# A change to a kernel

A Trainium2 kernel in Tile. Each change is traced through the code before it is run; then its result is given, and at the end why.

## The inputs

From the reference program:

~~~python
D_MODEL = 1024
BATCH = 1
SEQ = 256
DEPTH = 2
PLE_DIM = 256
N_EVEN = (DEPTH + 1) // 2
N_ODD = DEPTH // 2
DA_HEADS = 4
DA_HEAD_DIM = 64
DA_V_DIM = 2 * DA_HEAD_DIM
DA_QK_WIDTH = DA_HEADS * 2 * DA_HEAD_DIM
DA_WIDTH = DA_HEADS * DA_V_DIM
ROPE_THETA = 500000.0
ROT_DIM = DA_HEAD_DIM // 4
Q_BLOCK = 128
SC_WIDTH = 512
SC_WIDTH_CONV = 3
EVEN_IN_WIDTH = 3 * DA_QK_WIDTH // 2 * 2 // 2 * 0 + DA_QK_WIDTH * 2 + DA_WIDTH + 3 * SC_WIDTH
GM_WIDTH = D_MODEL
GM_GROUPS = 8
GM_GROUP_CH = GM_WIDTH // GM_GROUPS
GM_CHUNK = 128
D_FF = 2816
N_EXPERTS = 8
TOP_K = 2
MOE_BLOCK = 256
RMS_EPS = 1e-6
LN_EPS = 1e-5
HEAD_DIM = 64
D_MIX = D_MODEL
N_MIXERS = 4
N_GROUP_HEADS = D_MIX // (N_MIXERS * HEAD_DIM)
QB = 128
NEG = -1e30
TINY = 1e-30
BIG = 1e9
SWA_HEADS = N_GROUP_HEADS
SWA_KV_HEADS = 2
SWA_WINDOW = 128
MLA_HEADS = N_GROUP_HEADS
MLA_Q_RANK = 3 * D_MODEL // 16
MLA_KV_RANK = D_MODEL // 8
MLA_NOPE = 64
MLA_ROPE = 32
MLA_V = 64
ROPE_THETA_2 = 10000.0
NSA_CMP_LEN = 32
def setup_inputs(seed=0):
    out = dict(first_inputs(seed))
    for name, value in second_inputs(seed + 1).items():
        if name != "x":
            out[name + "_2"] = value
    return out
def setup_inputs(seed=0):
    import zlib
    import numpy as np
    out = dict(_drawn_inputs(seed))
    spreads = {}
    factors = {'ln_ple': 3.44,
     'c_ln_b': 4.944,
     'norm_mix_g_2': 8.0,
     'norm_mlp_g_2': 4.542,
     'b_ada_2': 2.674,
     'swa_sinks_2': 28.112,
     'mla_q_norm_g_2': 8.0,
     'mla_kv_norm_g_2': 8.0,
     'nsa_cmp_pos_k_2': 8.0,
     'nsa_cmp_pos_v_2': 31.15,
     'nsa_cmp_k_w1_2': 4.334,
     'nsa_cmp_k_w2_2': 4.198,
     'final_norm_g_2': 8.293}
    for name, (base, spread) in spreads.items():
        noise = np.random.default_rng([zlib.crc32(name.encode()), seed]).standard_normal(out[name].shape)
        drawn = base * np.exp(spread * noise) if base else spread * noise
        out[name] = jnp.asarray(drawn.astype(out[name].dtype))
    for name, factor in factors.items():
        out[name] = (out[name] * factor).astype(out[name].dtype)
    return out
~~~

## The kernel

This version passes the check below. Parts that the changes do not touch are left out, as marked.

~~~python
import contextlib
import math
import concourse.bass as bass
import concourse.tile as tile
from concourse import mybir
F32 = mybir.dt.float32
F32R = mybir.dt.float32r
BF = mybir.dt.bfloat16
I32 = mybir.dt.int32
U32 = mybir.dt.uint32
AF = mybir.ActivationFunctionType
OP = mybir.AluOpType
AX = mybir.AxisListType
PSUM = bass.MemoryType.PSUM
T = 256
# ... lines 16 to 139 left out
class Prog:
# ... lines 141 to 147 left out
    def pool(self, name, bufs=1, **k):
# ... lines 149 to 151 left out
    def psum(self, tag, name, shape=(128, 512), dt=F32):
        if tag not in self.banks:
            tag = "ac"
# ... lines 155 to 158 left out
    def ac(self, name, shape=(128, 512), dt=F32):
        return self.psum("ac", name, shape, dt)
# ... lines 161 to 164 left out
    def after(self, *ins):
        with contextlib.ExitStack() as st:
            for i in ins:
                st.enter_context(self.tc.issue_after(i.ins))
            yield
    def add(self, gen, follows=False):
# ... lines 171 to 200 left out
        self.at = []
# ... lines 202 to 251 left out
    def half(self, raw):
# ... lines 253 to 255 left out
        with self.after(*self.hold):
            self.halved = (nc.scalar.activation(hi, raw, AF.Copy),
# ... lines 258 to 296 left out
    def hilo(self, hi, lo, src):
        self.nc.scalar.activation(hi, src, AF.Copy)
# ... lines 299 to 313 left out
    def mmT(self, ps, w, x, j, nk=KD, start=True, m=128):
# ... lines 315 to 318 left out
        for k in range(nk):
            for p, q in ((whi, xhi), (whi, xlo), (wlo, xhi)):
                nc.tensor.matmul(ps, p[:, k, j:j + m], q[:, k, :], start=start and n == 0, stop=n == 3 * nk - 1,
                                 skip_group_check=True)
                n += 1
    def mmX(self, ps, x, w, tb, c0=0, nc_=256):
# ... lines 325 to 328 left out
        t = slice(128 * tb, 128 * tb + 128)
        for k in range(KD):
            for p, q in ((xhi, whi), (xhi, wlo), (xlo, whi)):
                nc.tensor.matmul(ps, p[:, k, t], q[:, k, c0:c0 + nc_], start=n == 0, stop=n == 3 * KD - 1,
                                 skip_group_check=True)
                n += 1
    def mmT2(self, pss, w, x, cs, shared=True, m=(128, 128)):
# ... lines 336 to 338 left out
        for k in range(KD):
            for n, (ps, c) in enumerate(zip(pss, cs)):
                for i, (p, q) in enumerate(((whi, xhi), (wlo, xhi), (whi, xlo))):
                    nc.tensor.matmul(ps, p[:, k, c:c + m[n]], q[:, k, :], start=k == i == 0 and not (n and shared),
                                     stop=k == KD - 1 and i == 2, skip_group_check=True)
    def mmX2(self, ps, x, w):
# ... lines 345 to 347 left out
        for k in range(KD):
            for b in range(2):
                t = slice(128 * b, 128 * b + 128)
                for i, (p, q) in enumerate(((xhi, whi), (xhi, wlo), (xlo, whi))):
                    nc.tensor.matmul(ps[:, b], p[:, k, t], q[:, k], start=k == i == 0 and not b,
                                     stop=k == KD - 1 and i == 2, skip_group_check=True)
    def xt(self, name, n=T):
        return self.p_x.tile([128, KD, n], F32R, tag="X", name=name)
    def out_pair(self, i, h):
# ... lines 357 to 359 left out
        ps = self.ac("oTp", (128, 2, 2, 128))
        for j in range(2):
            nc.vector.tensor_scalar(hg[:, j], h[:, j], g[:, 2 * i + j:2 * i + j + 1], None, op0=OP.mult)
            for b in range(2):
                nc.tensor.transpose(ps[:, b, j], hg[:, j, 128 * b:128 * b + 128], self.ident)
# ... lines 365 to 464 left out
    def spread(self, rc):
        nc = self.nc
        dg = self.p_s.tile([128, 2, 128], F32, tag="diag", name="diag")
        ps = self.psum("st", "rsp", (128, T))
        for b in range(2):
            d = nc.vector.tensor_scalar(dg[:, b], self.ident, rc[:, b:b + 1], None, op0=OP.mult)
            nc.tensor.matmul(ps[:, 128 * b:128 * b + 128], self.ones, dg[:, b], start=True, stop=True)
        r = self.p_s.tile([128, T], F32, tag="nr", name="nr", bufs=2)
        a = nc.scalar.activation(r, ps, AF.Copy)
# ... lines 474 to 478 left out
    def finish(self, i, ps, gate=None):
# ... lines 480 to 503 left out
    def ffn(self, nf, up, dkey, nxt, gate=None):
        acc = [self.ac(f"y{i}", (128, 2, T)) for i in range(4)]
        G = {}
        def down(f):
# ... lines 508 to 513 left out
            for dt in range(KD):
                ps = acc[dt // 2][:, dt % 2]
                n = 0
                for k in range(2):
                    for p, q in ((whi, ghi), (whi, glo), (wlo, ghi)):
                        self.nc.tensor.matmul(ps, p[:, k, 128 * dt:128 * dt + 128], q[:, k, :],
                                              start=f == 0 and n == 0 and dt % 2 == 0, stop=last and n == 5,
                                              skip_group_check=True)
# ... lines 522 to 533 left out
        ghi = self.p_ph.tile([128, 2, T], F32R, tag="ghi", name="ghi", bufs=2)
        glo = self.p_ph.tile([128, 2, T], F32R, tag="glo", name="glo", bufs=2)
        return ghi, glo
    def setup(self):
        nc, a = self.nc, self.a
        self.p_c = self.pool("const")
        self.home(self.pool("raw", 2 * self.nraw), self.nraw)
        self.p_hi = self.pool("hi", 2 * self.look + 2)
        self.p_lo = self.pool("lo", 2 * self.look + 2)
        for pool, tag in ((self.p_hi, "hi"), (self.p_lo, "lo")):
            self.home(pool, self.look + 1, tag, lambda i: self.i_get > self.i_three + 1 and i < self.i_raw2 - 6)
            self.homes[-1]["all"] = self.look + 1
        self.p_s = self.pool("small", 2)
        self.p_x = self.pool("x", 4)
        self.pm = self.pool("pm", 1, space=PSUM)
    def setup2(self):
        nc, a, c = self.nc, self.a, self.p_c
        self.hT = c.tile([128, KD, T], F32, name="hT")
        for i in range(4):
            nc.sync.dma_start(self.hT[:, 2 * i:2 * i + 2], a["xT"][:, 2 * i:2 * i + 2])
        self.sv = c.tile([128, 224], F32, name="sv_sb")
        nc.scalar.dma_start(self.sv, a["vec"])
        self._load(nc.scalar)
        self.svo = dict(VEC)
        self.bada = self.sv[:, 128:224]
        self.fill()
        self.ones = c.tile([128, 128], F32, name="ones")
        nc.vector.memset(self.ones, 1.0)
        self.eps_rms = c.tile([128, 1], F32, name="eps_rms")
        nc.vector.memset(self.eps_rms, RMS_EPS)
        t = self.p_ph.tile([128, 1], F32, name="t0")
        nc.scalar.activation(t, self.eps_rms, AF.Identity)
        self.eps_ln = c.tile([128, 1], F32, name="eps_ln")
        nc.vector.memset(self.eps_ln, LN_EPS)
        jp = self.p_ph.tile([128, 128], F32, name="jp")
        nc.gpsimd.iota(jp, pattern=[[-1, 128]], base=0, channel_multiplier=1, allow_small_or_imprecise_dtypes=True)
        self.ident = c.tile([128, 128], F32, name="ident")
        nc.vector.tensor_scalar(self.ident, jp, 0.0, None, op0=OP.is_equal)
        self.identr = c.tile([128, 128], F32R, name="identr")
        nc.vector.tensor_scalar(self.identr, jp, 0.0, None, op0=OP.is_equal)
        self.begin_x(self.col("ln_mix", 0))
        hl, last = [], ()
        for i in range(4):
            with self.after(*last):
                last = self.prep_x(i, self.hT[:, 2 * i:2 * i + 2])
            if i < 2:
                with self.after(*last):
                    hl.append(self.half(self.raws[0][i]))
                last = self.halved
        with self.after(*last):
            self._split(hl)
            self.pump()
        with self.after(*self.halved):
            for i in range(4):
                last = self.prep_r(i, self.hT[:, 2 * i:2 * i + 2], False)
        self.first = last
    def tables(self):
        nc, c = self.nc, self.p_c
        dn = c.tile([128, 384], F32, name="dn")
        nc.gpsimd.iota(dn[:, :128], pattern=[[-1, 128]], base=0, channel_multiplier=1,
                       allow_small_or_imprecise_dtypes=True)
        nc.gpsimd.iota(dn[:, 128:], pattern=[[-1, 256]], base=128, channel_multiplier=1,
                       allow_small_or_imprecise_dtypes=True)
        self.dn = dn
        self.mb = c.tile([128, 384], F32, name="mb")
        nc.vector.tensor_scalar(self.mb, dn, 0.0, -BIG, op0=OP.is_lt, op1=OP.mult)
        nc.vector.tensor_sub(dn, dn, self.mb)
    def col(self, nm, l=0, n=8):
        o = self.svo[nm] + l * n
        return self.sv[:, o:o + n]
    def late_consts(self):
        nc, c = self.nc, self.p_c
        self.dsw = c.tile([128, 384], F32, name="dsw")
        nc.vector.tensor_scalar(self.dsw, self.dn, 128.0, BIG, op0=OP.is_ge, op1=OP.mult)
        nc.vector.tensor_add(self.dsw, self.dsw, self.dn)
        self.dcm = c.tile([128, 2, 16], F32, name="dcm")
        nc.gpsimd.iota(self.dcm, pattern=[[128, 2], [-16, 16]], base=-31, channel_multiplier=1,
                       allow_small_or_imprecise_dtypes=True)
        t = c.tile([128, 2, 16], F32, name="dcm_t")
        nc.vector.tensor_scalar(t, self.dcm, 0.0, BIG, op0=OP.is_lt, op1=OP.mult)
        self.cval = c.tile([128, 2], F32, name="cval")
        nc.vector.tensor_scalar(self.cval, self.dcm[:, :, 0], 0.0, None, op0=OP.is_ge)
        nc.vector.tensor_add(self.dcm, self.dcm, t)
        self.sinks = c.tile([128, 8], F32, name="sinks")
        s = self.a["swa_sinks_2"]
        nc.scalar.dma_start(self.sinks, bass.AP(tensor=s.tensor, offset=s.offset, ap=[[0, 128], [1, 8]]))
        self.qsc = c.tile([128, 6], F32, name="qsc")
        for s0 in range(3):
            for h in range(4):
                nc.gpsimd.memset(self.qsc[64 * (h % 2):64 * (h % 2) + 64, 2 * s0 + h // 2:2 * s0 + h // 2 + 1],
                                 0.125 / SLOPES[3 * h + s0])
        pi = c.tile([128, 2], F32, name="posb")
        nc.gpsimd.iota(pi, pattern=[[128, 2]], base=0, channel_multiplier=1, allow_small_or_imprecise_dtypes=True)
        self.ropeB = self.rope_tables(pi, FREQ_B, "B")
    def rope_tables(self, pos, freqs, nm):
        nc, c = self.nc, self.p_c
        n = len(freqs)
        fr = self.p_s.tile([128, n], F32, tag="rfr", name="rfr", bufs=1)
        for i, f in enumerate(freqs):
            nc.gpsimd.memset(fr[:, i:i + 1], f)
        ang = self.p_s.tile([128, 2, 16], F32, tag="rang", name="rang", bufs=1)[:, :, :n]
        k = self.p_s.tile([128, 2, 16], F32, tag="rk", name="rk", bufs=1)[:, :, :n]
        ki = self.p_s.tile([128, 2, 16], I32, tag="rki", name="rki", bufs=1)[:, :, :n]
        for b in range(2):
            nc.vector.tensor_scalar(ang[:, b], fr, pos[:, b:b + 1], None, op0=OP.mult)
        nc.vector.tensor_scalar(ki, ang, 1.0 / (2 * math.pi), None, op0=OP.mult)
        nc.vector.tensor_copy(k, ki)
        c1 = 6.28125
        c2 = 0.0019350051879882812
        c3 = 2 * math.pi - c1 - c2
        for cc in (c1, c2, c3):
            nc.vector.scalar_tensor_tensor(ang, k, -cc, ang, op0=OP.mult, op1=OP.add)
        nc.vector.tensor_scalar(k, ang, math.pi, -2 * math.pi, op0=OP.is_gt, op1=OP.mult)
        nc.vector.tensor_add(ang, ang, k)
        nc.vector.tensor_scalar(k, ang, -math.pi, 2 * math.pi, op0=OP.is_lt, op1=OP.mult)
        nc.vector.tensor_add(ang, ang, k)
        nc.vector.tensor_scalar(ang, ang, 3.14159, -3.14159, op0=OP.min, op1=OP.max)
        cos = c.tile([128, 2, n], F32, name="cos" + nm)
        sin = c.tile([128, 2, n], F32, name="sin" + nm)
        nc.scalar.activation(sin, ang, AF.Sin)
        nc.scalar.activation(cos, ang, AF.Sin, scale=0.5)
        nc.vector.tensor_mul(cos, cos, cos)
        nc.vector.tensor_scalar(cos, cos, -2.0, 1.0, op0=OP.mult, op1=OP.add)
        return cos, sin
    def rope(self, t1, t2, cos, sin, shape, pool, nm):
        nc = self.nc
        u = [pool.tile(list(shape), F32, tag=f"{nm}{i}", name=f"{nm}{i}") for i in range(4)]
        nc.vector.tensor_mul(u[0], t1, cos)
        nc.vector.tensor_mul(u[1], t2, sin)
        nc.vector.tensor_mul(u[2], t2, cos)
        nc.vector.tensor_mul(u[3], t1, sin)
        nc.vector.tensor_sub(t1, u[0], u[1])
        nc.vector.tensor_add(t2, u[2], u[3])
    def ple_proj(self, l):
        nc, a = self.nc, self.a
        pt, hi, lo = self.pt
        w = self.get(("pple", l))
        self.hilo(hi, lo, pt)
        pp = self.big("pp", [128, KD, T])
        for i in range(4):
            ps = self.ac("pps", (128, 2, T))
            for j in range(2):
                self.mmT(ps[:, j], w, (hi, lo), 128 * (2 * i + j), nk=2)
            self.nc.scalar.activation(pp[:, 2 * i:2 * i + 2], ps, AF.Copy)
        return pp
    def ple(self, l, nxt):
        nc = self.nc
        p = self.p_ph
        pt = p.tile([128, 2, T], F32, name="pt")
        nc.scalar.dma_start(pt, self.a["pT"][l])
        self.pt = (pt, p.tile([128, 2, T], F32R, name="pThi"), p.tile([128, 2, T], F32R, name="pTlo"))
        pp = self.ple_proj(l)
        x = self.nx[0:2]
        for i in range(4):
            w = self.get(("gple", l, i))
            if i == 3:
                self.pump()
            ps = self.mm("pg", (128, 2, T))
            if i:
                for j in range(2):
                    self.mmT(ps[:, j], w, x, 128 * j)
            else:
                self.mmT2([ps[:, 0], ps[:, 1]], w, x, (0, 128))
                self.get_r()
                self.begin_x(*nxt)
            sg = self.p_ph.tile([128, 2, T], F32, tag="sg", name="sg", bufs=2)
# ... lines 700 to 707 left out
    def ada_init(self):
# ... lines 709 to 714 left out
        nc.vector.tensor_reduce(self.csel, self.ident.rearrange("p (g c) -> p c g", c=8), axis=AX.X, op=OP.add)
    def ada(self, pool, l):
# ... lines 717 to 719 left out
        for k0 in range(0, 64, 2):
            if k0:
                yield
# ... lines 723 to 730 left out
        ps = self.psum("st", "adaps", (128, 6, 8))
# ... lines 732 to 738 left out
    def da_mixer(self):
# ... lines 740 to 762 left out
        wait = []
# ... lines 764 to 792 left out
        def trans(h):
            ps = self.ac("qkT", (128, 512))
            for c0 in (0, 512):
                for b in range(2):
                    nc.tensor.transpose(ps[:, c0 // 2 + 128 * b:c0 // 2 + 128 * b + 128],
                                        qk[:, b, c0 + 128 * h:c0 + 128 * h + 128], self.ident)
            nc.scalar.activation(qp[0:64, h, 0], ps[0:64, 0:256], AF.Copy)
            nc.scalar.activation(qp[64:128, h, 1], ps[64:128, 0:256], AF.Copy)
# ... lines 801 to 836 left out
    def da_norm(self, i, oA, xhi, xlo):
        nc, p = self.nc, self.p_ph
        while len([h for h in oA if h // 2 == i]) < 2:
            yield
# ... lines 841 to 848 left out
        yield
        ps = self.ac("onT", (128, 2, T))
        for h in (0, 1):
            o = oA[2 * i + h]
            for b in range(2):
                nc.vector.tensor_scalar(o[:, b], o[:, b], r[:, 2 * h + b:2 * h + b + 1], None, op0=OP.mult)
                nc.tensor.transpose(ps[:, h, 128 * b:128 * b + 128], o[:, b], self.ident)
        sl = slice(2 * i, 2 * i + 2)
# ... lines 857 to 859 left out
    def da_tables(self, posi, posf, lpt, lpp, lsum):
# ... lines 861 to 864 left out
        nc.vector.tensor_reduce(lsum, lpp, axis=AX.X, op=OP.add)
# ... lines 866 to 876 left out
    def softmax(self, s, ps, op, dist, scale, nm, sm, sink=None):
        nc = self.nc
        for b, sl in ((0, slice(0, 128)), (1, slice(128, 384))):
# ... lines 880 to 887 left out
    def ptrans(self, e, nm):
        nc = self.nc
        ps = self.psum("pT", "pTp", (128, 384))
        for i, (c, o) in enumerate(((0, 0), (128, 128), (256, 256))):
            nc.tensor.transpose(ps[:, o:o + 128], e[:, c:c + 128], self.ident)
        return ps
    def da_head(self, h, qp, kT, v, oA):
        nc, p = self.nc, self.p_ph
        S = []
# ... lines 897 to 900 left out
        yield
# ... lines 902 to 908 left out
        yield
        nc.vector.reciprocal(sm, sm)
        nc.vector.tensor_scalar(sm[:, 1], sm[:, 1], self.nlam, None, op0=OP.mult)
        for b, sl in ((0, slice(0, 128)), (1, slice(128, 384))):
# ... lines 913 to 915 left out
        yield
        ps = self.ptrans(E[0], "w")
        pt = p.tile([128, 384], F32, tag="pt", name="pt", bufs=2)
        nc.scalar.activation(pt, ps, AF.Copy)
        yield
        o = self.psum("oT", "oT", (128, 2, 128))
        hs = slice(128 * h, 128 * h + 128)
# ... lines 923 to 926 left out
        nc.scalar.activation(oA[h], o, AF.Copy)
    def gm_consts(self):
# ... lines 929 to 933 left out
        nc.vector.scalar_tensor_tensor(tri, self.dn[:, 0:128], 1e20, self.ident, op0=OP.is_ge, op1=OP.add)
# ... lines 935 to 943 left out
    def gm_mixer(self):
# ... lines 945 to 950 left out
        sums = p.tile([128, 2, 4], F32, name="lns")
# ... lines 952 to 967 left out
        def ln():
            mu = p.tile([128, 2], F32, name="lnmu")
            nc.vector.tensor_reduce(mu, sums, axis=AX.X, op=OP.add)
# ... lines 971 to 977 left out
            yield
            for tb in range(2):
# ... lines 980 to 982 left out
                yield
# ... lines 984 to 994 left out
        for i in range(4):
            ps = self.ac("vs", (128, 2, 2, 128))
# ... lines 997 to 1008 left out
    def moe(self, nxt):
# ... lines 1010 to 1027 left out
        def rows(s, b, q, f):
            ps = self.ac("xtp", (128, 512), F32R)
# ... lines 1030 to 1033 left out
        def act(out, ps):
            return nc.scalar.activation(out, ps, AF.Copy)
# ... lines 1036 to 1048 left out
        for b in range(2):
            nc.tensor.transpose(lp[:, b], lgs[:, 128 * b:128 * b + 128], self.ident[:NE, :NE])
# ... lines 1051 to 1084 left out
        nc.vector.tensor_reduce(place, w8, axis=AX.X, op=OP.add)
# ... lines 1086 to 1088 left out
        def placed(out, x):
            nc.vector.tensor_mul(w8, Pm, x[:, None, :].to_broadcast(sq))
            return nc.vector.tensor_reduce(out, w8, axis=AX.X, op=OP.add)
# ... lines 1092 to 1100 left out
        nc.vector.tensor_reduce(ovm, over, axis=AX.X, op=OP.max)
# ... lines 1102 to 1145 left out
        def slotsT(S, es, ghl, z=""):
# ... lines 1147 to 1154 left out
            nc.vector.tensor_reduce(gs, pg, axis=AX.X, op=OP.add)
            for n0 in range(0, m, 2):
                n1 = min(n0 + 2, m)
                ps = self.ac("STp", (128, 2, T), F32R)
# ... lines 1159 to 1167 left out
        def gather(e):
            S = slots((e,)) if e else first
            last = [None, None]
            g = self.p_x.tile([128, 2, KD, 128], F32R, tag="X", name="xg")
            for i in range(2):
                for s in range(2):
                    ps = self.psum("ac" if s or e else "mm", "xgp", (128, 4, 128))
# ... lines 1175 to 1179 left out
                    if s:
                        last[0] = nc.scalar.activation(o, ps, AF.Copy)
                    else:
                        last[1] = nc.vector.tensor_copy(o, ps)
                    yield
# ... lines 1185 to 1190 left out
        def gather_plain():
            g = self.big("xs", [128, KD, NE - NL, 64])
            for e0 in range(NL, NE, 3):
# ... lines 1194 to 1196 left out
                yield
                for k in range(KD):
                    ps = self.ac("xgp", (128, n, 64))
# ... lines 1200 to 1204 left out
                    if k % 2:
                        nc.scalar.activation(o, ps, AF.Copy)
                        yield
# ... lines 1208 to 1217 left out
        def up(e, f, prev):
            n = 512 if f < 5 else 256
            H = []
            for nm in ("m1", "m3"):
# ... lines 1222 to 1225 left out
                if e < NL:
                    g = xg[e]
                    for key in up_keys(nm, e, f):
                        whi, wlo = self.get(key)
                        for k in range(whi.shape[1]):
                            for s, w in ((0, whi), (0, wlo), (1, whi)):
                                nc.tensor.matmul(ps[:, :n], g[s][:, m // 3], w[:, k], start=m == 0,
                                                 stop=m == 23, skip_group_check=True)
                                m += 1
                        self.tick()
                else:
# ... lines 1237 to 1239 left out
                    for h in range(2):
                        for key in keys[2 * h:2 * h + 2]:
                            w[key[2] % 2, key[3]] = self.get(key)
                        for k in range(4 * h, 4 * h + 4):
                            for q in range(2):
# ... lines 1245 to 1247 left out
                                nc.tensor.matmul(ps[64 * q:64 * q + 64, :c], g[:, k], x[:, kk], start=k == 0,
                                                 stop=k == KD - 1, skip_group_check=True)
# ... lines 1250 to 1255 left out
            for z, c in ((slice(0, 128), n),) if e < NL or f < 2 else ((slice(0, 64), 512), (slice(64, 128), 256)):
# ... lines 1257 to 1260 left out
        def gtrans(e, f):
            t = G.pop((e, f))
            ps = self.psum("gT", "gTp", (128, 4, 128))
            if e < NL:
                nf = 4 if f < 5 else 2
                for j in range(nf):
                    nc.tensor.transpose(ps[:, j], t[:, 128 * j:128 * j + 128], self.ident)
# ... lines 1268 to 1273 left out
            for j in range(4):
                c = 128 if f < 2 or j < 2 else 64
                nc.tensor.transpose(ps[:, j, :c], t[:c, 128 * j:128 * j + 128], self.ident[:c, :c])
# ... lines 1277 to 1282 left out
        def down(e, f):
            if e < NL:
# ... lines 1285 to 1287 left out
                for h, key in enumerate(down_keys(e, f)):
                    whi, wlo = self.get(key)
                    for q in range(2):
                        for k in range(2):
                            kk = 2 * h + k
                            for i, (l, r) in enumerate(((hi, whi), (hi, wlo), (lo, whi))):
                                nc.tensor.matmul(Y[e][q], l[:, kk], r[:, k, 512 * q:512 * q + 512],
                                                 start=f == 0 and h == 0 and k == 0 and i == 0,
                                                 stop=f == 5 and k == 1 and i == 2, skip_group_check=True)
# ... lines 1297 to 1301 left out
            for key in down_keys(e, f):
                w = self.get(key)
                n = key[2] % 2
                for k in range(2):
                    kk = 2 * key[3] + k
                    for q in range(2):
                        nc.tensor.matmul(Y[e][64 * q:64 * q + 64], gt[:, kk, 64 * n:64 * n + 64],
                                         w[:, k, 512 * q:512 * q + 512], start=key[2] == 0 and kk == 0,
                                         stop=key[2] == 5 and k == 1, skip_group_check=True)
                self.done()
                self.tick()
        def combine(e):
# ... lines 1314 to 1317 left out
            for q in range(2):
                sl = slice(512 * q, 512 * q + 512)
# ... lines 1320 to 1322 left out
            yield
            for i in range(4):
                ps = self.ac("sc", (128, 2, T))
# ... lines 1326 to 1331 left out
                yield
        def combine_plain(e):
# ... lines 1334 to 1337 left out
            yield
            for i in range(2):
                P = [self.ac("sc", (128, 2, T)) for _ in range(2)]
                for j in range(2):
                    c = 256 * i + 128 * j
                    for q in range(2):
                        z = slice(64 * q, 64 * q + 64)
# ... lines 1345 to 1353 left out
                yield
# ... lines 1355 to 1377 left out
    def moe_rest(self, xtk, cni, slots, slotsT, ghl):
# ... lines 1379 to 1381 left out
        with tc.If(n > 128):
            xg = [p.tile([128, 4, 128], F32, tag="gtl", name="xg2", bufs=2) for _ in range(2)]
            W = [self.p_x.tile([128, 2048], F32, tag="X", name="w2") for _ in range(2)]
# ... lines 1385 to 1400 left out
            for e, off in [(e, 128) for e in range(NL)] + [(e, o) for e in range(NL, NE) for o in (64, 192)]:
                S = slots((e,), off)
                ST, gs = slotsT(S, (e,), ghl)
                P = [self.ac("P20"), self.ac("P21")]
# ... lines 1405 to 1413 left out
                for f in range(6):
# ... lines 1415 to 1426 left out
                    for j in range(n // 128):
                        nc.tensor.transpose(gT[:, j], t[:, 128 * j:128 * j + 128], self.ident)
                    nc.vector.tensor_copy(tt[:, :n // 128], gT[:, :n // 128])
                    for h in range(n // 256):
                        w = load(("m2", e, f, h))
                        for q in range(2):
                            for k in range(2):
                                nc.tensor.matmul(Y[q], tt[:, 2 * h + k], w[:, k, 512 * q:512 * q + 512],
                                                 start=f == 0 and h == 0 and k == 0, stop=f == 5 and k == 1,
                                                 skip_group_check=True)
# ... lines 1437 to 1463 left out
    def group(self, ps, w, x, c0, m, bias, half=None):
# ... lines 1465 to 1468 left out
        t = self.p_ph.tile([128, T], F32, tag="zt", name="zt", bufs=3)
# ... lines 1470 to 1472 left out
    def mix2(self, l):
# ... lines 1474 to 1501 left out
        def put(out, tb, rows=slice(0, 128), scale=1.0, cols=slice(0, T), b=None):
            t, b0 = tb
            nc.scalar.activation(out, t[rows, cols], AF.Identity, bias=(b0 if b is None else b)[rows], scale=scale)
        def transposed(z, m, out, row0=0):
            ps = self.ac("zT", (128, 2, 128))
            for b in range(2):
                nc.tensor.transpose(ps[:, b, :m], z[row0:row0 + m, 128 * b:128 * b + 128],
                                    self.ident[row0:row0 + m, row0:row0 + m])
            nc.vector.tensor_copy(out, ps[:, :, :m])
        def values(nm, tb, m=128):
# ... lines 1512 to 1514 left out
            yield o
# ... lines 1516 to 1523 left out
        put(m1[:108], z1, slice(0, 108))
        gl = p.tile([128, 2, 12], F32, name="gl")
        kpe = p.tile([128, 2, 32], F32, name="kpe")
        ps = self.ac("z1T", (128, 2, 44))
        for b in range(2):
            nc.tensor.transpose(ps[:, b], m1[64:108, 128 * b:128 * b + 128], self.ident[64:108, 64:108])
# ... lines 1530 to 1545 left out
        def twice(tb, nm):
            t, b = tb
            r = [p.tile([128, T], F32, tag="kd", name=f"{nm}{i}", bufs=4) for i in range(2)]
            for i in range(2):
                d, o = slice(64 * i, 64 * i + 64), slice(64 - 64 * i, 128 - 64 * i)
# ... lines 1551 to 1560 left out
        for i, nm in enumerate("kv"):
            t = p.tile([128, T], F32, name="c" + nm + "2")
            d = slice(64 * i, 64 * i + 64)
# ... lines 1564 to 1607 left out
    def pair(self, po, kt, i, q, k, v, dist, slopes, ahi, alo, sinks=None, gates=None, part=(True, True), scale=None):
        nc, p = self.nc, self.p_ph
        S = [self.psum(t, "S", (128, 384)) for t in ("S", "mm")]
# ... lines 1611 to 1613 left out
        yield
# ... lines 1615 to 1629 left out
        yield
        nc.vector.reciprocal(sm, sm)
        for n in range(2):
            if gates is not None:
                nc.vector.tensor_mul(sm[:, n], sm[:, n], gates[n])
            for b, sl in ((0, slice(0, 128)), (1, slice(128, 384))):
                nc.vector.tensor_scalar(s[n][:, sl], s[n][:, sl], sm[:, n, b:b + 1], None, op0=OP.mult)
        yield
        pt = []
        for n in range(2):
            pp = self.ptrans(s[n], "w")
            pt.append(p.tile([128, 384], F32, tag="pt", name="pt", bufs=4))
            nc.scalar.activation(pt[n], pp, AF.Copy)
        yield
        def pv(o):
            for n in range(2):
                nc.tensor.matmul(o[n], v[n][:, 0], pt[n][:, 0:256], start=part[0], stop=False, skip_group_check=True)
            for n in range(2):
                nc.tensor.matmul(o[n][:, 128:256], v[n][:, 1], pt[n][:, 256:384], start=False, stop=part[1],
                                 skip_group_check=True)
        self.pv_out(po, kt + i, ahi, alo, part, pv)
    def pv_out(self, po, kk, ahi, alo, part, f):
        if part[0]:
            po[kk] = self.psum("oT", "oT", (128, T))
        o = po[kk]
        f((o[0:64], o[64:128]))
        if part[1]:
            self.hilo(ahi[:, kk], alo[:, kk], o)
    def cmp_pair(self, po, i, q, slopes, ahi, alo, gates):
        nc, p = self.nc, self.p_ph
        assert self.compressed
        S = [self.psum(t, "Sc", (128, 2, 16)) for t in ("S", "mm")]
        for b in range(2):
            for n in range(2):
                nc.tensor.matmul(S[n][:, b, :15], q[n][:, 128 * b:128 * b + 128], self.kcmp[64 * n:64 * n + 64, :15],
                                 start=True, stop=True)
        yield
        s = p.tile([128, 2, 2, 16], F32, tag="cs", name="cs", bufs=3)
        sv = s[:, :, :, :15]
        nm = p.tile([128, 2, 2], F32, tag="nm", name="nm", bufs=4)
        sm = p.tile([128, 2, 2], F32, tag="sm", name="sm", bufs=4)
        for n in range(2):
            nc.vector.tensor_sub(sv[:, n], S[n][:, :, :15], self.dcm[:, :, :15])
            nc.vector.tensor_scalar(sv[:, n], sv[:, n], slopes[n], None, op0=OP.mult)
        nc.vector.tensor_reduce(nm, sv, axis=AX.X, op=OP.max, negate=True)
        for n in range(2):
            for b in range(2):
                nc.scalar.activation(sv[:, n, b], sv[:, n, b], AF.Exp, bias=nm[:, n, b:b + 1],
                                     accum_out=sm[:, n, b:b + 1])
        yield
        nc.vector.reciprocal(sm, sm)
        for n in range(2):
            nc.vector.tensor_mul(sm[:, n], sm[:, n], gates[n])
            nc.vector.tensor_mul(sm[:, n], sm[:, n], self.cval)
            for b in range(2):
                nc.vector.tensor_scalar(sv[:, n, b], sv[:, n, b], sm[:, n, b:b + 1], None, op0=OP.mult)
        yield
        pp = self.psum("pT", "cTp", (16, 2, T))
        for n in range(2):
            for b in range(2):
                nc.tensor.transpose(pp[:15, n, 128 * b:128 * b + 128], sv[:, n, b], self.ident)
        pt = p.tile([16, 2, T], F32, tag="cpt", name="cpt", bufs=1)
        nc.scalar.activation(pt[:15], pp[:15], AF.Copy)
        yield
        def pv(o):
            for n in range(2):
                nc.tensor.matmul(o[n], self.vcmp[:15], pt[:15, n], start=False, stop=True, skip_group_check=True)
        self.pv_out(po, 4 + i, ahi, alo, (False, True), pv)
    def compress(self, l, cc, p):
        nc, sw = self.nc, self.sw
        self.kcmp = p.tile([128, 16], F32, name="kcmp")
        self.vcmp = p.tile([16, 64], F32, name="vcmp")
        for x in "kv":
            w1 = self.big("cw1" + x, [128, 16, 128])
            nc.scalar.dma_start(w1, self.a["cw1" + x][l])
            pos = sw["pos" + x]
            blk = p.tile([128, 16, 16], F32, tag="cpt", name="blk", bufs=1)
            c = cc[x]
            for j in range(2):
                src = c[:, 16 * j:16 * j + 240].rearrange("p (n j i) -> p j n i", j=8, i=2)[:, :, :, 0]
# ... lines 1710 to 1718 stand in the diff
            nc.vector.tensor_mul(u[:, :15], hT[:, :15], hT[:, :15])
            nc.vector.tensor_scalar(u[:, :15], u[:, :15], 0.044715, 1.0, op0=OP.mult, op1=OP.add)
            nc.vector.tensor_mul(u[:, :15], u[:, :15], hT[:, :15])
            nc.vector.tensor_scalar(u[:, :15], u[:, :15], -2.0 * math.sqrt(2.0 / math.pi), 80.0, op0=OP.mult,
                                    op1=OP.min)
            nc.scalar.activation(u[:, :15], u[:, :15], AF.Exp)
            nc.vector.tensor_scalar(u[:, :15], u[:, :15], 1.0, None, op0=OP.add)
            nc.vector.reciprocal(u[:, :15], u[:, :15])
            nc.vector.tensor_mul(hT[:, :15], hT[:, :15], u[:, :15])
            yield
            po = self.ac("cmo", (128, 64))
            if x == "k":
                nc.tensor.matmul(po[:, :15], sw["w2k"].rearrange("p a b -> p (a b)"), hT[:, :15], start=True, stop=True)
                nc.vector.tensor_copy(self.kcmp[:, :15], po[:, :15])
            else:
                nc.tensor.matmul(po[:15], hT[:, :15], sw["w2v"], start=True, stop=True)
                nc.vector.tensor_copy(self.vcmp[:15], po[:15])
                self.compressed = True
            yield
    def mla_pre(self, l, m0, m1, mk_, kpe, ahi, alo):
        nc, sw, p = self.nc, self.sw, self.p_ph
        sq = [self.p_s.tile([128, 2, T], F32, tag="sq0", name="msq", bufs=3)[:, 0] for _ in range(3)]
        for q, m, n in zip(sq, (m0, m1, mk_), (128, 64, 128)):
            nc.scalar.activation(q[:n], m[:n], AF.Square)
        gq = self.col("mla_q_norm_g_2", l, 2)
        nc.vector.tensor_scalar(m0, m0, gq[:, 0:1], None, op0=OP.mult)
        nc.vector.tensor_scalar(m1[:64], m1[:64], gq[:64, 1:2], None, op0=OP.mult)
        nc.vector.tensor_scalar(mk_, mk_, self.col("mla_kv_norm_g_2", l, 1), None, op0=OP.mult)
        yield
        ps = self.ac("mss", (128, 2, 2))
        for b in range(2):
            s = slice(128 * b, 128 * b + 128)
            nc.tensor.matmul(ps[:, 0, b:b + 1], sq[0][:, s], self.ones[:, 0:1], start=True, stop=False)
            nc.tensor.matmul(ps[:, 0, b:b + 1], sq[1][:64, s], self.ones[:64, 0:1], start=False, stop=True)
            nc.tensor.matmul(ps[:, 1, b:b + 1], sq[2][:, s], self.ones[:, 0:1], start=True, stop=True)
        ss = p.tile([128, 2, 2], F32, name="mss")
        nc.vector.tensor_scalar(ss[:, 0], ps[:, 0], 128.0 / 192.0, None, op0=OP.mult)
        nc.vector.tensor_copy(ss[:, 1], ps[:, 1])
        r = p.tile([128, 2, 2], F32, name="mr")
        self.rsqrt(r.rearrange("p a b -> p (a b)"), ss.rearrange("p a b -> p (a b)"), 1.0 / 128, RMS_EPS)
        yield
        qm = p.tile([128, 2, 4, 96], F32, name="qm")
        km = p.tile([128, 2, 4, 96], F32, name="km")
        vm = p.tile([128, 2, 4, 64], F32, name="vm")
        for b in range(2):
            s = slice(128 * b, 128 * b + 128)
            ps = self.ac("qm", (128, 384))
            nc.tensor.matmul(ps, m0[:, s], sw["uqa"], start=True, stop=False)
            nc.tensor.matmul(ps, m1[:64, s], sw["uqb"], start=False, stop=True)
            pk = self.ac("kvm", (128, 4, 128))
            nc.tensor.matmul(pk, mk_[:, s], sw["ukv"], start=True, stop=True)
            yield
            nc.vector.tensor_scalar(qm[:, b].rearrange("p h d -> p (h d)"), ps, r[:, 0, b:b + 1], None, op0=OP.mult)
            nc.vector.tensor_scalar(km[:, b, :, 0:64], pk[:, :, 0:64], r[:, 1, b:b + 1], None, op0=OP.mult)
            nc.scalar.activation(vm[:, b], pk[:, :, 64:128], AF.Identity, scale=r[:, 1, b:b + 1])
            yield
        cos, sin = self.ropeB
        cb4 = cos[:, :, None, :].to_broadcast([128, 2, 4, 16])
        sb4 = sin[:, :, None, :].to_broadcast([128, 2, 4, 16])
        self.rope(qm[:, :, :, 64:80], qm[:, :, :, 80:96], cb4, sb4, (128, 2, 4, 16), p, "rb")
        self.rope(kpe[:, :, 0:16], kpe[:, :, 16:32], cos, sin, (128, 2, 16), p, "rc")
        nc.vector.tensor_copy(km[:, :, :, 64:96], kpe[:, :, None, :].to_broadcast([128, 2, 4, 32]))
        yield
        qk = self.big("mqk", [96, 4, 512])
        for h in range(4):
            ps = self.ac("mqT", (128, 512))
            for b in range(2):
                nc.tensor.transpose(ps[:96, 128 * b:128 * b + 128], qm[:, b, h], self.ident)
                nc.tensor.transpose(ps[:96, 256 + 128 * b:256 + 128 * b + 128], km[:, b, h], self.ident)
            nc.scalar.activation(qk[:, h], ps[:96], AF.Copy)
            if h % 2:
                yield
        po = {}
        self.add_first([self.pair(po, 2, i, [qk[:, h, 0:256] for h in hs], [qk[:, h, 256:512] for h in hs],
                                  [vm[:, :, h] for h in hs], self.mb, None, ahi, alo, scale=96.0 ** -0.5)
                        for i, hs in enumerate(((0, 1), (2, 3)))])
    def mod_in(self, l, half):
        mod = self.mod[l]
        o = 24 * half
        g = self.p_c.tile([128, 8], F32, name=f"G{l}{half}")
# ... lines 1799 to 1853 left out
    def phase(self, name, nbig, **banks):
        tp = self.tc.tile_pool
        with tp(name="ph_" + name, bufs=1, reuse_waits="tile") as p, \
# ... lines 1857 to 1859 left out
            self.banks = dict(mm=3, st=1, ac=4)
            self.banks.update(banks)
            yield
    @contextlib.contextmanager
    def more_raw(self, name, side, n):
        with self.tc.tile_pool(name=name, bufs=2 * n, side=side, reuse_waits="tile") as pool:
            h = self.home(pool, n, ok=lambda i: i < self.i_raw2)
            yield
            assert h["free"] == n
        self.homes.remove(h)
    def build(self):
# ... lines 1871 to 1897 left out
        with self.more_raw("raw3", "left", 2), self.phase("moe", 1, Y=2, ac=2):
# ... lines 1899 to 1904 left out
        for l in range(2):
            with self.phase(f"m{l}", 2, S=1, oT=1, ac=2):
# ... lines 1907 to 1919 left out
def tables(inputs):
# ... lines 1921 to 1923 left out
        for row in np.asarray(inputs[nm]).reshape(2 if nm in ("mla_q_norm_g_2", "mla_kv_norm_g_2") else 1, -1):
# ... lines 1925 to 1929 left out
    r = {
# ... lines 1931 to 1937 left out
        "cc": np.repeat(inputs["c_2"][0].reshape(64, 16).T, 8, axis=0),
# ... lines 1939 to 1964 left out
~~~

## The check

Each version is built for the chip and then run in the instruction-level simulator with its race detector on. The run must end, and the outputs must be finite and agree with the reference within bounds. A version can fail by a data race, a semaphore race, a deadlock, NaN or inf, wrong values, a read of memory that it has not written, or a refusal by the build. The simulator fills memory that was never written with NaN and refuses most reads of bytes that still belong to an earlier tile. Tile gives a tile its slot at its first write; tiles of one tag take their slots in the order in which the code first writes them, while other ready work may be reordered; a deadlock over slots is found when the kernel is built. The race detector takes semaphore waits and drains, with what follows from them, as order. Queue order serves between TensorE's matmuls and transposes, except in the row-tile case below; on another engine it does not order a compute instruction's write after an earlier compute instruction's read, whatever the distance. It also counts as data races, when nothing orders them, two engines on one PSUM bank and 32-partition quadrant, reads included; two matmuls from different row tiles of one tiling mode into one bank and quadrant; and two Pool instructions in which different Q7 cores both read or both write the same 16 partitions, the cores being counted from each operand's start partition. A wait on an engine's compute instruction covers its earlier compute instructions. Most reads of SBUF or PSUM bytes last written under another tensor's name are refused, padding included.

## Change 1, to the kernel above

~~~diff
--- before.py
+++ after.py
@@ -1710,9 +1710,23 @@
                 nc.vector.tensor_tensor(blk[:, 8 * j:8 * j + 8, :15], src,
                                         pos[:, 8 * j:8 * j + 8, None].to_broadcast([128, 8, 15]), op=OP.add)
             yield
-            ps = self.ac("cmh", (128, 16))
+            ps = self.ac("cmh", (128, 256))
             for j in range(16):
-                nc.tensor.matmul(ps[:, :15], w1[:, j], blk[:, j, :15], start=j == 0, stop=j == 15)
+                o = slice(32 * (j % 4), 32 * (j % 4) + 15)
+                nc.tensor.matmul(ps[o, 0:128], blk[:, j, :15], w1[:, j], start=j < 4, stop=j >= 12,
+                                 skip_group_check=True)
+            hq = p.tile([128, T], F32, tag="zt", name="hq", bufs=3)
+            for j in range(4):
+                o = slice(32 * j, 32 * j + 15)
+                if j % 2:
+                    nc.scalar.activation(hq[o, 0:128], ps[o, 0:128], AF.Copy)
+                else:
+                    nc.vector.tensor_copy(hq[o, 0:128], ps[o, 0:128])
+            yield
+            ps = ps[:, 128:144]
+            for j in range(4):
+                o = slice(32 * j, 32 * j + 15)
+                nc.tensor.matmul(ps[:, :15], hq[o, 0:128], self.ident[o, o], start=j == 0, stop=j == 3)
             hT = p.tile([128, 16], F32, name="chid", tag="chid", bufs=1)
             u = p.tile([128, 16], F32, tag="chu", name="chu", bufs=1)
             nc.scalar.activation(hT[:, :15], ps[:, :15], AF.Copy)
~~~

### Trace

1. Inventory of the hunk, all in `compress`, run once for "k" and once for "v".
- `ps` of tag `ac` grows from (128, 16) to (128, 256) F32: 64 B to 1,024 B per partition, still one 2 KiB bank.
- Sixteen matmuls change roles: stationary `blk[:, j, :15]`, moving `w1[:, j]`, output `ps[32*(j%4) : +15, 0:128]`, with `start=j < 4` and `stop=j >= 12`.
- New SBUF tile `hq`, tag `zt`, bufs=3, [128, 256] F32, filled by four copies split over ScalarE and VectorE.
- A new `yield`, with `ps` live across it.
- `ps` is rebound to columns 128:144 of the same tile, and four new matmuls write `ps[:, :15]` from `hq[o, 0:128]` and `self.ident[o, o]`.

2. First matmul group, operands. For j=0, `blk[:, 0, :15]` is 128 × 15 and `w1[:, 0]` is 128 × 128, so K=128, M=15, N=128. The output is 15 partitions × 128 columns, `ps[0:15, 0:128]`. j=1 goes to 32:47, j=2 to 64:79, j=3 to 96:111, j=4 back to 0:15, j=15 to 96:111. Starts 0/32/64/96 are legal column tiles. `blk` columns 0:15 of every j were written by the two `tensor_tensor` calls (j halves 0:8 and 8:16), so column 15 of a row, which is unwritten, is never read. `w1` comes from the DMA. Shapes agree.

3. First group, accumulation bits. Does the start of j=1 wipe what j=0 wrote? The Trainium skill's page on PSUM says that `first_mm` clears the bank only over the 32-partition quadrants that the matmul writes. j=0 clears quadrant 0, j=1 quadrant 1, j=2 quadrant 2, j=3 quadrant 3. j=4, with `start=False`, finds quadrant 0's bits set on columns 0:128 and adds. The four partial sums survive, each opened once by `start=j < 4` with `j % 4`.

4. First group, order within TensorE. All sixteen contract over 128 partitions, so all use the full row extent. They differ only in column tile, and those sit in different quadrants. j=0 and j=4 share a quadrant and a row extent, so queue order serves.

5. The copies. j=0: VectorE reads `ps[0:15, 0:128]` into `hq[0:15, 0:128]`. j=1: ScalarE, 32:47. j=2: VectorE, 64:79. j=3: ScalarE, 96:111. Can the two engines collide on the bank? The quadrants are disjoint (0 and 2 against 1 and 3), and same-bank accesses of one tensor by two engines are serialized by Tile besides. The writes to `hq` are disjoint as well. Each copy reads matmul results behind Tile's semaphore.

6. Slots. `hq` matches the [128, T] F32 shape of `zt` in `group`, so the tag does not grow. `zt` holders are read by the `group` consumers; most of those lines are left out. `ps` now spans a yield with ac=2 in phase `m{l}`. Suppose another generator asks for a third `ac` tile: its first write may have to wait for the release of `cmh`, whose remaining users need only `hq`, `ident` and the `chid` tile, not another `ac` slot, and may be scheduled as ready work. No cycle shows in the printed lines.

7. Second group, operands. j=0: `hq[0:15, 0:128]` stationary, 15 × 128, and `ident[0:15, 0:15]` moving, 15 × 15. K=15, M=128, output `ps[0:128, 0:15]`, physical columns 128:143. j=1 has both operands at partitions 32:47, j=2 at 64:79, j=3 at 96:111. The operands share a start each time, and only partitions written in step 5 are read. The diagonal blocks of `ident` are identity, so the product is the transpose of each partial sum, and the four add up to the original hidden activation. Arithmetic is right, layout [channel, block] included.

8. Second group, bits. j=0 with `start=True` clears the bits of the bank in all four quadrants; columns 0:128 have already been copied out and are not accumulated on again. j=1..3 with `start=False` add on columns 128:143, provided that they run after j=0.

9. Second group, order. Which row tiles are these? A contraction that starts at partition 0, 32, 64 or 96 with K=15 takes row tile 0, 1, 2 or 3 of the 32-row mode. All four write M=128 partitions, hence all four quadrants, of one bank, at the very same addresses. The Trainium skill's PSUM page states that different row tiles may not access one bank at the same time, that software has to synchronize them, and that two such writes in one tiling mode raise the collision error or give wrong sums. Queue order therefore does not serve here.

10. Does some semaphore order j=0 before j=1? Matmul 0 waits on VectorE's copy of quadrant 0, and matmul 1 on ScalarE's copy of quadrant 1. Both copies precede matmul 0 in the dependency graph, and no engine reads `ps[:, :15]` until the `activation` into `hT` after j=3. No chain goes from completion of matmul 0 to issue of matmul 1. Tile gives two TensorE instructions queue order only. The suspicion stands: pairs (0,1), (1,2), (2,3) are unordered writes into one bank and quadrant.

11. Comparison with untouched lines. `mla_pre` accumulates K=128 and then K=64 at partition 0, which are different row extents, not two row tiles of one mode. `cmp_pair` reads `kcmp[64 * n:64 * n + 64]` from two row tiles, but sends n=0 to the `S` bank and n=1 to `mm`. The new matmuls lack that separation.

12. Remaining lines: `hT`, `u` and the later chain read `ps[:, :15]` with the same shape as before. The `activation` waits for matmul 3, the last of the group.

13. Weighing. Values, bits, shapes and the printed slot use hold. The single fault is the accumulation from four row tiles into one PSUM region with only queue order between them. It is present on every schedule, since nothing inserts a wait. The forecast is a data race reported at the second matmul of the new `ident[o, o]` loop, in the first call for "k".

Verdict before the run: it fails with a data race (chance of passing: 4 in 100).

### Result

The version failed with a data race.

~~~text
PsumBankConflict: PSUM bank conflict (core 0): PE WRITE(cmh_15335) and the earlier PE WRITE(cmh_15335) both use PSUM bank 5, partitions 0-31, and nothing orders them: the earlier instruction is PE instruction #6259 and engine PE is only synchronized with PE instructions through #6233. PSUM collision: two Tensor Engine matmuls from different row tiles (stationary operands at SBUF partitions 0 and 32, tiling mode 32x128) write the same PSUM bank quadrant (partitions 0-127 and 0-127) without ordering. The PE array runs different row tiles of one tiling mode concurrently; on trn2 this is NRT error 1004 (PSUM_COLLISION) at 4 or more fp32 columns per matmul and silently wrong sums at 1-2 columns.
Prior Instruction I-15428 :  PE Matmult wait:S[Activation_49]>=788 out=[dt.float32@cmh_15335_set+128:[[256, 128], [1, 15]]] in=[dt.float32@ident_114_set:[[128, 15], [1, 15]], dt.float32@hq_15352_set:[[256, 15], [1, 128]]] start_tensor_calc=True stop_tensor_calc=False tile_size=(32, 128) tile_position=(0, 0) 
Current Instruction I-15429 :  PE Matmult out=[dt.float32@cmh_15335_set+128:[[256, 128], [1, 15]]] in=[dt.float32@ident_114_set+4128:[[128, 15], [1, 15]], dt.float32@hq_15352_set+8192:[[256, 15], [1, 128]]] start_tensor_calc=False stop_tensor_calc=False tile_size=(32, 128) tile_position=(32, 0) 
~~~

## Trying a fix

Steps 9 and 10 found this: I-15428 and I-15429, row tiles (0, 0) and (32, 0) of mode 32x128, both write `cmh` columns 128:143 unordered. A repair must give the `ident[o, o]` loop one row tile; full-height operands do so, once the unwritten gap rows of `hq` are zero.

~~~diff
--- before.py
+++ after.py
@@ -1717,4 +1717,5 @@
                                  skip_group_check=True)
             hq = p.tile([128, T], F32, tag="zt", name="hq", bufs=3)
+            nc.vector.memset(hq[:, 0:128], 0.0)
             for j in range(4):
                 o = slice(32 * j, 32 * j + 15)
@@ -1727,5 +1728,5 @@
             for j in range(4):
                 o = slice(32 * j, 32 * j + 15)
-                nc.tensor.matmul(ps[:, :15], hq[o, 0:128], self.ident[o, o], start=j == 0, stop=j == 3)
+                nc.tensor.matmul(ps[:, :15], hq[:, 0:128], self.ident[:, o], start=j == 0, stop=j == 3)
             hT = p.tile([128, 16], F32, name="chid", tag="chid", bufs=1)
             u = p.tile([128, 16], F32, tag="chu", name="chu", bufs=1)
~~~

All four matmuls now contract over partitions 0:128, so they share one row tile and queue order serves. `ident[:, o]` still picks rows 32j to 32j+14; the memset makes every other row finite, so each adds zero. Tile orders the copies after the memset. The new risk is that the memset, now the first write of `hq`, takes its `zt` slot earlier, but the order within the tag is unchanged. A fault hidden behind the first remains possible, though none shows. Chance of passing: 89 in 100.

The patched version passed the check.

The run confirms that one row tile for the four `ident` matmuls, with zeros in the gap rows of `hq`, passes; the patched version was not run on a chip. It cures the fault and keeps the four column-tile partial sums. It gives up the 15-row contractions, and both engines' copies now follow a memset. The memset and the full-height operands were not tested apart, so the need for the memset rests on the code. The try's "must give" is too strong: a separate PSUM bank for each row tile, or a wait on each matmul's completion before the next one, would also meet the rule.

## Why change 1 failed

The rule is stated by the message and by the Trainium skill's PSUM page: two matmuls from different row tiles of one tiling mode may not write one bank and quadrant unless software orders them. Queue order is all that Tile gives here. Before the change, the sixteen matmuls into `ps[:, :15]` all contracted over 128 partitions, in one row tile. A chip would be harmed: at 15 fp32 columns, the message gives error 1004.

The trace in hindsight. The forecast was right, and by the real cause. Steps 9 and 10 decided it. Step 10 reached the right conclusion but has one false detail: "matmul 1 on ScalarE's copy". The second matmul prints no wait; the printed Activation wait sits on the first. The VectorE wait given there to matmul 0 is not printed; it is likely met elsewhere. Step 12 is wrong that `u` and the later chain read `ps[:, :15]`: only the `activation` into `hT` does, and the later lines read `hT` and `u`. The result settles whether any semaphore separates j=0 from j=1: none does. It does not test the pairs (1,2) and (2,3). Step 6 left the `zt` readers and other `ac` users to left-out lines; the patched version keeps both tiles and builds.

To carry over. When a change has matmuls whose operands start at different 32-partition offsets with short K, accumulating or not, check whether their outputs share a PSUM bank and quadrant; a `start`/`stop` group gives row tiles no order. If K=128 matmuls replace them, the gap rows must first be written with finite values, and one of the two operands must be zero there.
